# A change to a kernel

A Trainium2 kernel in Tile. Each change is traced through the code before it is run; then its result is given, and at the end why.

## The inputs

From the reference program:

~~~python
D_MODEL = 2048
BATCH = 1
SEQ = 256
DEPTH = 1
HEAD_DIM = 128
A_HEADS = 4
MOBA_BLOCK = 256
MOBA_TOPK = 3
MOBA_Q_CHUNK = 64
B_HEADS = 4
FOX_Q_BLOCK = 128
CONV_CH = 512
CONV_WIDTH = 31
D_Q_HEADS = 8
D_KV_HEADS = 2
D_HEAD_DIM = 64
WINDOW = 128
N_BUCKETS = 32
MAX_DISTANCE = 1024
N_BIAS_HEADS = A_HEADS + D_Q_HEADS
N_BRANCHES = 4
D_FF = -(-8 * D_MODEL // (3 * 256)) * 256
RMS_EPS = 1e-6
LN_EPS = 1e-5
A_W = A_HEADS * HEAD_DIM
B_W = B_HEADS * HEAD_DIM
D_QW = D_Q_HEADS * D_HEAD_DIM
D_KVW = D_KV_HEADS * D_HEAD_DIM
IN_SPLITS = (A_W, A_W, A_W, B_W, B_W, B_W, B_HEADS, 2 * CONV_CH, D_QW, D_KVW, D_KVW, N_BRANCHES * D_MODEL)
IN_OFFSETS = tuple(int(v) for v in np.cumsum(IN_SPLITS)[:-1])
IN_W = int(sum(IN_SPLITS))
kernel_name = 'hybrid_gated_moba_fox_conformer_swa'
_drawn_inputs = setup_inputs
def setup_inputs(seed: int = 0) -> dict:
    key = jax.random.key(seed)
    ks = jax.random.split(key, 24)
    d = D_MODEL
    return {
        'x': _normal(ks[0], (BATCH, SEQ, d), 1.0),
        'c': _normal(ks[1], (BATCH, d), 1.0),
        'rel_bias': _normal(ks[2], (N_BUCKETS, N_BIAS_HEADS), 0.5),
        'w_mod': _normal(ks[3], (DEPTH, d, 6 * d), 0.5 * d ** -0.5),
        'b_mod': _normal(ks[4], (DEPTH, 6 * d), 0.02),
        'mix_norm_pre': 1.0 + _normal(ks[5], (DEPTH, d), 0.05),
        'mix_norm_post': 1.0 + _normal(ks[6], (DEPTH, d), 0.05),
        'w_in': _normal(ks[7], (DEPTH, d, IN_W), d ** -0.5),
        'fox_bias': jax.random.uniform(ks[8], (DEPTH, B_HEADS), jnp.float32, minval=1.0, maxval=4.0),
        'conv_w': _normal(ks[9], (DEPTH, CONV_WIDTH, CONV_CH), CONV_WIDTH ** -0.5),
        'conv_b': _normal(ks[10], (DEPTH, CONV_CH), 0.02),
        'conv_ln_g': 1.0 + _normal(ks[11], (DEPTH, CONV_CH), 0.05),
        'conv_ln_b': _normal(ks[12], (DEPTH, CONV_CH), 0.02),
        'sinks': _normal(ks[13], (DEPTH, D_Q_HEADS), 1.0),
        'w_branch_a': _normal(ks[14], (DEPTH, A_W, d), A_W ** -0.5),
        'w_branch_b': _normal(ks[15], (DEPTH, B_W, d), B_W ** -0.5),
        'w_branch_c': _normal(ks[16], (DEPTH, CONV_CH, d), CONV_CH ** -0.5),
        'w_branch_d': _normal(ks[17], (DEPTH, D_QW, d), D_QW ** -0.5),
        'w_out': _normal(ks[18], (DEPTH, d, d), d ** -0.5),
        'ffn_norm_pre': 1.0 + _normal(ks[19], (DEPTH, d), 0.05),
        'ffn_norm_post': 1.0 + _normal(ks[20], (DEPTH, d), 0.05),
        'w_ffn_gate': _normal(ks[21], (DEPTH, d, D_FF), d ** -0.5),
        'w_ffn_up': _normal(ks[22], (DEPTH, d, D_FF), d ** -0.5),
        'w_ffn_down': _normal(ks[23], (DEPTH, D_FF, d), D_FF ** -0.5),
    }
def setup_inputs(seed=0):
    import zlib
    import numpy as np
    out = dict(_drawn_inputs(seed))
    spreads = {}
    factors = {'mix_norm_pre': 3.018,
     'mix_norm_post': 3.629,
     'conv_b': 7.81,
     'conv_ln_g': 5.115,
     'conv_ln_b': 27.658,
     'sinks': 22.089,
     'ffn_norm_pre': 2.962,
     'ffn_norm_post': 4.12}
    for name, (base, spread) in spreads.items():
        noise = np.random.default_rng([zlib.crc32(name.encode()), seed]).standard_normal(out[name].shape)
        drawn = base * np.exp(spread * noise) if base else spread * noise
        out[name] = __import__('jax').numpy.asarray(drawn.astype(out[name].dtype))
    for name, factor in factors.items():
        out[name] = (out[name] * factor).astype(out[name].dtype)
    return out
~~~

## The kernel

This version passes the check below. Parts that the changes do not touch are left out, as marked.

~~~python
from contextlib import ExitStack
import numpy as np
import concourse.bass as bass
import concourse.bacc as bacc
import concourse.tile as tile
from concourse import mybir
from concourse.bass_utils import run_bass_kernel_spmd
F32 = mybir.dt.float32
F32R = mybir.dt.float32r
AF = mybir.ActivationFunctionType
ALU = mybir.AluOpType
PSUM = bass.MemoryType.PSUM
DRAM = bass.MemoryType.DRAM
P = 128
T = 256
D = 2048
KD = D // P
FF = 5632
KF = FF // P
NF = FF // 512
RMS_EPS = 1e-6
LN_EPS = 1e-5
TAPS = 31
NEG = -3.0e38
NRAW = 4
NSPLIT = 5
NSLOT = 30
STAGES = ((0, 1), (1, 3), (3, 6), (6, 10), (10, 16))
EARLY_GATES = 5
LAG = 2
LEAD = 2
HOP = 3
POOLS = (2,3,0,0,0)
LEADS = (0, 0, 0, 0, 0)
HEADS = (1, 1, 1, 1, 1)
MAXBG = 2
BUDGET = 1.0
CUT = 0
F_FIRST = 4
F_EARLY = 14
POOL_BACK = 28
POOL_EVERY = 2
ORDER = (2, 0, 1, 3)
PROJ = ("cg", "ca", "dkv", "aq", "ak", "av", "bq", "bk", "bv", "dq")
def _tiles(w):
    k, n = w.shape
    return np.ascontiguousarray(w.reshape(k // P, P, n // 512, 512).transpose(2, 1, 0, 3))
def _cols(v):
    return np.ascontiguousarray(v.reshape(-1, P).T)
def layout(i):
    w_in = np.asarray(i["w_in"])[0]
    off = np.cumsum([0, 512, 512, 512, 512, 512, 512, 4, 1024, 512, 128, 128])
    aq, ak, av, bq, bk, bv, bf, cu, dq, dk, dv, gl = off.tolist()
    hp = np.concatenate([np.concatenate([np.arange(64) + 64 * c, np.arange(64) + 64 * (c + 4)]) for c in range(4)])
    a = {}
    starts = {"cg": cu + 512, "ca": cu, "aq": aq, "ak": ak, "av": av, "bq": bq, "bk": bk, "bv": bv}
    mats = []
    for n in PROJ:
        if n == "dkv":
            continue
        cols = dq + hp if n == "dq" else np.arange(starts[n], starts[n] + 512)
        mats.append(w_in[:, cols])
    for b in ORDER:
        for j in range(4):
            s = gl + 2048 * b + 512 * j
            mats.append(w_in[:, s:s + 512])
    a["w_in"] = np.ascontiguousarray(np.stack(mats).reshape(25, KD, P, 512).transpose(0, 2, 1, 3))
    kv = np.concatenate([np.arange(dk, dk + 128), np.arange(dv, dv + 128), np.arange(bf, bf + 4)])
    a["w_kv"] = np.ascontiguousarray(w_in[:, kv].reshape(KD, P, 260).transpose(1, 0, 2))
    br = [np.asarray(i["w_branch_" + n])[0] for n in "abc"] + [np.asarray(i["w_branch_d"])[0][hp]]
    a["w_br"] = np.stack([_tiles(w) for w in br])
    a["w_out"] = _tiles(np.asarray(i["w_out"])[0])
    a["w_gate"] = _tiles(np.asarray(i["w_ffn_gate"])[0])
    a["w_up"] = _tiles(np.asarray(i["w_ffn_up"])[0])
# ... lines 75 to 87 left out
    a["k_tri"] = np.triu(np.ones((P, P), f))
    a["k_sel"] = np.repeat(np.eye(4, dtype=f)[:, :, None], T, axis=2).reshape(4, 1024)
    dist = 255 - np.arange(384)
    limits = np.array([16, 21, 27, 35, 46, 59, 77, 99, 128, 166, 216])
    dd = np.maximum(dist, 0)
    bucket = np.where(dd < 16, dd, 15 + (dd[:, None] >= limits).sum(1))
    hot = np.zeros((32, 384), f)
    hot[bucket, np.arange(384)] = 1.0
# ... lines 96 to 101 left out
class Kernel:
    def __init__(self, ctx, tc, a, out):
        self.tc, self.nc, self.a, self.out = tc, tc.nc, a, out
        pool = lambda name, bufs, **k: ctx.enter_context(tc.tile_pool(name=name, bufs=bufs, **k))
# ... lines 106 to 114 left out
        self.units, self.subs = [], []
# ... lines 116 to 118 left out
    def name(self, s):
        self.count += 1
        return f"{s}_{self.count}"
    def slot(self, dt=F32):
        return self.slotp.tile([P, 1024], dt, name=self.name("slot"), tag="slot")
    def small(self):
        return self.smallp.tile([P, 512], F32, name=self.name("ps"), tag="ps")
    def stat(self, n):
        return self.statp.tile([P, n], F32, name=self.name("st"), tag="st")
    def fixed(self, n, dt=F32):
        return self.const.tile([P, n], dt, name=self.name("cst"))
    def const_in(self, key, eng=None):
        src = self.a[key]
        t = self.const.tile(list(src.shape), F32, name="in_" + key)
        (eng or self.nc.gpsimd).dma_start(t, src)
        return t
    def row_in(self, dst, src, n):
        self.nc.gpsimd.dma_start(dst, bass.AP(tensor=src.tensor, offset=src.offset, ap=[[0, P], [1, n]]))
    def unit(self, ap, nk, n):
        self.units.append({"ap": ap, "n": nk * n, "subs": 0})
        return len(self.units) - 1
    def gemm(self, w, k0, k1, n, lhs, post, tail=0, head=0, spare=0):
        state = {}
        subs = []
        for ka in range(k0, k1, 4):
            kb = min(ka + 4, k1)
            u = self.unit(w[:, ka:kb], kb - ka, n)
            for k in range(ka, kb, 2):
                subs.append(self.sub(u, k, (k - ka) * n, n, min(2, kb - k)))
        self.subs += subs
        last = len(subs) - 1
        groups = [subs[:head]] if head else []
        groups += [[x] for x in subs[head:len(subs) - tail]]
        groups += [subs[-tail:]] if tail else []
        for x in subs[:spare]:
            x["spare"] = True
        for g in groups:
            g[0]["events"] = ev = []
            order = [(0, 1)] if len(g) == 1 else [(0,), (1,)]
            for ts in order:
                for x in g:
                    ev.append(self.event(x, ts, state, k0, k1, n, lhs, post, x is subs[-1]))
    def sub(self, u, k, off, n, nk):
        self.units[u]["subs"] += 1
        return {"kind": "w", "u": u, "off": off, "n": n, "k": k, "nk": nk, "spare": False}
    def event(self, s, ts, state, k0, k1, n, lhs, post, last):
        def run():
            self.gemm_pe(s, ts, state, k0, k1, n, lhs)
            if last:
                post(state["acc"], ts)
            if 1 in ts:
                s["wh"] = s["wl"] = None
                self.ahead -= not s["spare"]
        return run
    def first_event(self, s, i, post):
        def run():
            acc = [self.small(), self.small()]
            wh, wl = (s[n].rearrange("p (k n) -> p k n", k=2)[:, i] for n in ("wh", "wl"))
            xh, xl = self.lhs_h(0)
            for t in range(2):
                for m, (x, w) in enumerate(((xh, wh), (xh, wl), (xl, wh))):
                    self.nc.tensor.matmul(acc[t], lhsT=x[:, t * P:(t + 1) * P], rhs=w, start=m == 0, stop=m == 2)
            post(acc, (0, 1))
            if i == 1:
                s["wh"] = s["wl"] = None
                self.ahead -= 1
        return run
    def gemm_pe(self, s, ts, state, k0, k1, n, lhs):
        nc = self.nc
        k = s["k"]
        if k == k0 and 0 in ts:
            state["acc"] = [self.small(), self.small()]
        acc = state["acc"]
        wh = s["wh"].rearrange("p (k n) -> p k n", k=s["nk"])
        wl = s["wl"].rearrange("p (k n) -> p k n", k=s["nk"])
        for i in range(s["nk"]):
            xh, xl = lhs(k + i)
            for t in ts:
                for m, (x, w) in enumerate(((xh, wh), (xh, wl), (xl, wh))):
                    nc.tensor.matmul(acc[t][:, :n], lhsT=x[:, t * P:(t + 1) * P], rhs=w[:, i, :],
                                     start=(k + i == k0 and m == 0), stop=(k + i == k1 - 1 and m == 2))
    def mod(self, idx, tail):
        u = self.unit(self.a["w_mod"][idx], 1, D)
        self.units[u]["subs"] = 1
        self.subs.append({"kind": "m", "u": u, "idx": idx, "tail": tail})
    def load(self, u):
        if u < len(self.units):
            d = self.units[u]
            raw = self.rawp.tile([P, 2048], F32, name=self.name("raw"), tag="raw")
            dst = raw[:, :d["n"]].rearrange("p (k n) -> p k n", k=d["ap"].shape[1])
            self.nc.sync.dma_start(dst, d["ap"])
            d["raw"], d["left"] = raw, d["subs"]
    def split(self, q):
        if q >= len(self.subs):
            return
        nc, s = self.nc, self.subs[q]
        d = self.units[s["u"]]
        raw = d["raw"]
        if s["kind"] == "m":
            nc.vector.tensor_tensor_reduce(raw, raw, self.c_act, scale=1.0, scalar=0.0, op0=ALU.mult, op1=ALU.add,
                                           accum_out=self.mcol[:, s["idx"]:s["idx"] + 1])
            if s["tail"]:
                s["tail"]()
        else:
            n = s["nk"] * s["n"]
            if s["spare"]:
                wh, wl = self.slot(F32R), self.slot(F32R)
            else:
                wh = self.splitp.tile([P, 1024], F32R, name=self.name("wh"), tag="wh")
                wl = self.splitp.tile([P, 1024], F32R, name=self.name("wl"), tag="wl")
                self.ahead += 1
            r = raw[:, s["off"]:s["off"] + n]
            nc.scalar.activation(wh[:, :n], r, AF.Copy)
            eng = nc.gpsimd if s.get("pool") else nc.vector
            eng.tensor_tensor(wl[:, :n], r, wh[:, :n].bitcast(F32), op=ALU.subtract)
            s["wh"], s["wl"] = wh[:, :n], wl[:, :n]
        d["left"] -= 1
        if d["left"] == 0:
            self.load(s["u"] + NRAW)
    def drive(self):
        for q, s in enumerate(self.subs):
            if s["kind"] == "m":
                self.fill()
                continue
            for ev in s.get("events", ()):
                self.fill()
                self.step()
                ev()
            if "post" in s:
                s["post"]()
        while self.bg or self.queue:
            self.step()
    def fill(self):
        while self.nxt < len(self.subs):
            s = self.subs[self.nxt]
            if s["kind"] == "w" and not s["spare"] and self.ahead >= NSPLIT:
                return
            self.split(self.nxt)
            self.nxt += 1
    def spawn(self, g, wait=0):
        self.bg.append([g, wait])
    def step(self):
        spent = 0.0
        while self.queue and sum(len(i) > 2 for i in self.bg) < MAXBG:
            self.bg.append([self.queue.pop(0), 0, True])
        for item in list(self.bg):
            if item[1] > 0:
                item[1] -= 1
                continue
            if spent >= BUDGET:
                continue
            try:
                item[1], cost = next(item[0])
                item[1] -= 1
                spent += cost
            except StopIteration:
                self.bg.remove(item)
    def hilo(self, hi, lo, src, scale=None):
        nc = self.nc
        if scale is None:
            nc.scalar.activation(hi, src, AF.Copy)
            nc.vector.tensor_tensor(lo, src, hi.bitcast(F32), op=ALU.subtract)
        else:
            nc.scalar.activation(hi, src, AF.Copy, scale=scale)
            nc.vector.scalar_tensor_tensor(lo, src, scale, hi.bitcast(F32), op0=ALU.mult, op1=ALU.subtract)
    def rstd(self, sums, width, eps):
        nc = self.nc
        n = sums.shape[-1]
        r = self.stat(1)
        if n > 1:
            nc.vector.reduce_sum(r, sums, axis=mybir.AxisListType.X)
        else:
            nc.vector.tensor_copy(r, sums)
        nc.vector.tensor_scalar(r, r, 1.0 / width, eps, op0=ALU.mult, op1=ALU.add)
        nc.scalar.activation(r, r, AF.Sqrt)
        o = self.stat(1)
        nc.vector.reciprocal(o, r)
        return o
    def setup(self):
        nc = self.nc
        self.c_col = self.fixed(KD)
        nc.sync.dma_start(self.c_col, self.a["c"])
        self.ident = self.const_in("k_ident", nc.sync)
        self.x = {}
        self.load_x(0)
# ... lines 304 to 308 left out
        at = 0
# ... lines 310 to 320 left out
        nc.scalar.activation(self.c_col, self.c_col, AF.Silu)
        nc.scalar.activation(self.stat(1), self.ones[:, 0:1], AF.Sqrt)
    def load_x(self, t):
        for h in range(2):
            self.x[t, h] = s = self.slot()
            self.nc.sync.dma_start(s, self.a["x"][t * P:(t + 1) * P, h * 1024:(h + 1) * 1024])
    def c_rows(self, h):
        nc = self.nc
        diag = self.hrp.tile([P, 4, P], F32, name=self.name("hr"), tag="hr")
        ps = self.small()
        for k in range(4):
            nc.vector.tensor_scalar(diag[:, k], self.ident, self.c_col[:, 4 * h + k:4 * h + k + 1], None, op0=ALU.mult)
            nc.tensor.matmul(ps[:, k * P:(k + 1) * P], lhsT=self.ones, rhs=diag[:, k], start=True, stop=True)
        return lambda: nc.vector.tensor_copy(self.c_act[:, h * 512:(h + 1) * 512], ps)
    def setup_late(self):
        nc = self.nc
# ... lines 337 to 343 left out
        nc.vector.memset(tab[:32, :13], 0.0)
        nc.gpsimd.dma_start(tab[:32, :12], self.a["rel_bias"])
        nc.gpsimd.dma_start(tab[:32, 512:896], self.a["k_hot"])
        mask = self.slot()
        nc.gpsimd.dma_start(mask[:13, :384], self.a["k_mask"])
        yield 8, 0.0
        ps = self.small()
        nc.tensor.matmul(ps[:13, :384], lhsT=tab[:32, :13], rhs=tab[:32, 512:896], start=True, stop=True)
        yield 1, 0.0
        nc.vector.tensor_tensor(mask[:13, 512:896], ps[:13, :384], mask[:13, :384], op=ALU.add)
        self.rvec = self.dramp.tile([13, 384], F32, name="rvec")
        nc.gpsimd.dma_start(self.rvec, mask[:13, 512:896])
    def bias_tile(self, h0, n):
        s = self.slot()
        v = s[:, :n * 256].rearrange("p (h k) -> p h k", h=n)
        r = self.rvec[:, :]
        self.nc.gpsimd.dma_start(v, bass.AP(tensor=r.tensor, offset=r.offset + h0 * 384, ap=[[1, P], [384, n], [1, 256]]))
        return v
    def sumsq(self, srcs):
        n = len(srcs)
        st = self.stat(n)
        for i, s in enumerate(srcs):
            junk = self.small()
            w = s.shape[-1]
            self.nc.scalar.activation(junk[:, :w], s, AF.Square, accum_out=st[:, i:i + 1])
        return st
    def x_start(self):
        nc = self.nc
        self.xnT = [None] * 4
        self.xpair = 0
        chunks = lambda t: [self.x[t, h][:, s * 512:(s + 1) * 512] for h in range(2) for s in range(2)]
        self.dr = self.slot()[:, :2 * P].rearrange("p (t q) -> p t q", t=2)
        def diag(t, st):
            nc.vector.tensor_scalar(self.dr[:, t], self.ident, self.rstd(st, D, RMS_EPS), None, op0=ALU.mult)
        copies = [self.c_rows(h) for h in range(2)]
        st = self.sumsq(chunks(0))
        copies[0]()
        copies.append(self.c_rows(2))
        copies[1]()
        copies.append(self.c_rows(3))
        copies[2]()
        copies[3]()
        diag(0, st)
        self.split(self.nxt)
        self.nxt += 1
        diag(1, self.sumsq(chunks(1)))
        self.x_pair()
        self.x_pair()
    def x_pair(self):
        nc = self.nc
        p = self.xpair
        if p == 8:
            return
        self.xpair += 1
        ps = self.small().rearrange("p (c t) -> p c t", c=2)
        for c in range(2):
            k = 2 * p + c
            for t in range(2):
                nc.tensor.matmul(ps[:, c, t * P:(t + 1) * P], lhsT=self.x[t, k // 8][:, (k % 8) * P:(k % 8 + 1) * P],
                                 rhs=self.dr[:, t], start=True, stop=True)
        if p % 2 == 0:
            self.xnT[p // 2] = self.slot().rearrange("p (c t) -> p c t", c=4)
        nc.scalar.activation(self.xnT[p // 2][:, (p % 2) * 2:(p % 2) * 2 + 2], ps, AF.Copy)
        if p % 4 == 3:
            self.x.pop((0, p // 4))
            self.x.pop((1, p // 4))
        if p == 7:
            self.dr = None
    def mod_chunk(self, n, k):
        nc = self.nc
        sh, sc = (k, KD + k) if n == "m" else (3 * KD + k, 4 * KD + k)
        A, B = getattr(self, "A_" + n)[:, k:k + 1], getattr(self, "B_" + n)[:, k:k + 1]
        v = self.stat(1)
        nc.vector.tensor_scalar(v, self.mcol[:, sc:sc + 1], self.b_mod[:, sc:sc + 1], 1.0, op0=ALU.add, op1=ALU.add)
        nc.vector.tensor_tensor(A, v, getattr(self, "norm_" + n)[:, k:k + 1], op=ALU.mult)
        nc.vector.tensor_tensor(B, self.mcol[:, sh:sh + 1], self.b_mod[:, sh:sh + 1], op=ALU.add)
        if n == "f":
            return
        if k % 4 == 0:
            self.hT.append(tuple(self.slot(F32R).rearrange("p (c t) -> p c t", c=4) for _ in range(2)))
        if k % 2:
            self.x_pair()
        hraw = self.hrp.tile([P, T], F32, name=self.name("hr"), tag="hr")
        nc.vector.tensor_scalar(hraw, self.xnT[k // 4][:, k % 4], A, B, op0=ALU.mult, op1=ALU.add)
        hi, lo = self.hT[k // 4]
        self.hilo(hi[:, k % 4], lo[:, k % 4], hraw)
        if k % 4 == 3:
            self.xnT[k // 4] = None
    def lhs_h(self, k):
        hi, lo = self.hT[k // 4]
        return hi[:, k % 4], lo[:, k % 4]
    def proj_post(self, name, n, first, last):
        def post(acc, ts):
            nc = self.nc
            gate = last and name[0] == "g"
            if first:
                self.part[name] = self.slot()[:, :2 * n].rearrange("p (t n) -> p t n", t=2)
                for t in ts:
                    nc.scalar.activation(self.part[name][:, t], acc[t][:, :n], AF.Tanh if gate else AF.Copy,
                                         scale=0.5 if gate else 1.0)
            else:
                tmp = self.slot()[:, :2 * n].rearrange("p (t n) -> p t n", t=2)
                for t in ts:
                    nc.scalar.activation(tmp[:, t], acc[t][:, :n], AF.Copy)
                nc.gpsimd.tensor_tensor(self.part[name], self.part[name], tmp, op=ALU.add)
                if gate:
                    self.spawn(self.late_tanh(self.part[name]), HOP)
            if last:
                self.done_proj(name)
        return post
    def late_tanh(self, v):
        self.nc.scalar.activation(v, v, AF.Tanh, scale=0.5)
        yield 1, 0.0
    def done_proj(self, name):
        self.ready.add(name)
        for key, need, fn in self.waiting[:]:
            if need <= self.ready:
                self.waiting.remove((key, need, fn))
                self.queue.append(fn())
    def conv(self):
        nc = self.nc
        g, a = self.part.pop("cg"), self.part.pop("ca")
        nc.scalar.activation(g, g, AF.Tanh, scale=0.5)
        yield 1, 0.0
# ... lines 468 to 499 left out
        ps = self.small()
# ... lines 501 to 510 left out
        ps = self.small()
# ... lines 512 to 524 left out
        hi, lo = (self.slot(F32R).rearrange("p (c t) -> p c t", c=4) for _ in range(2))
# ... lines 526 to 529 left out
    def flip(self, v):
        step, size = v.ap[-1]
        return bass.AP(tensor=v.tensor, offset=v.offset + (size - 1) * step, ap=list(v.ap)[:-1] + [[-step, size]])
    def feature_major(self, src, n, scale, flip=False):
        nc = self.nc
        dst = self.slot()[:, :n * T].rearrange("p (c t) -> p c t", c=n)
# ... lines 536 to 549 left out
    def softmax_probs(self, heads, logits, bias, sink):
        nc = self.nc
        res = {}
        for t in (1, 0):
            L = 256 if t else 128
# ... lines 555 to 598 left out
        ps = self.small().rearrange("p (h q) -> p h q", h=4)
# ... lines 600 to 605 left out
    def values(self, ps, h, vsrc, c0, n, pt, b):
        nc = self.nc
        pt0, pt1 = pt
        v = lambda s: vsrc[:, s, c0:c0 + n]
        nc.tensor.matmul(ps[b:b + n, :P], lhsT=v(0), rhs=pt0[:, h, :P], start=True, stop=True)
        nc.tensor.matmul(ps[b:b + n, P:], lhsT=v(0), rhs=pt0[:, h, P:], start=True, stop=False)
        nc.tensor.matmul(ps[b:b + n, P:], lhsT=v(1), rhs=pt1[:, h], start=False, stop=True)
    def branch_out(self, i, emit):
        hi, lo = (self.slot(F32R).rearrange("p (c t) -> p c t", c=4) for _ in range(2))
        for c0 in (0, 2):
            ps = self.small().rearrange("p (c t) -> p c t", c=2)
            for c in range(2):
                emit(ps[:, c], c0 + c)
            yield 1, 0.0
            self.hilo(hi[:, c0:c0 + 2], lo[:, c0:c0 + 2], ps)
            yield 1, 0.6
        yield HOP, 0.0
        self.branch[i] = (hi, lo)
    def attn_a(self):
        nc = self.nc
        bias = self.bias_tile(0, 4)
        qT = yield from self.feature_major(self.part.pop("aq"), 4, P ** -0.5, True)
        kT = yield from self.feature_major(self.part.pop("ak"), 4, 1.0)
        def logits(ps, h, t, L):
            nc.tensor.matmul(ps, lhsT=qT[:, h, t * P:(t + 1) * P], rhs=kT[:, h, :L], start=True, stop=True)
        pt = yield from self.softmax_probs(4, logits, lambda h: bias[:, h], None)
        v = self.part.pop("av")
        yield from self.branch_out(0, lambda ps, h: self.values(ps, h, v, h * P, P, pt, 0))
# ... lines 634 to 643 left out
        nc.scalar.activation(u, u, AF.Exp, scale=-1.0)
        nc.scalar.activation(w, u, AF.Ln, bias=1.0)
# ... lines 646 to 653 left out
        bias = self.bias_tile(12, 1)
        yield HOP, 0.8
        ps = self.small()
# ... lines 657 to 666 left out
        def logits(ps, h, t, L):
            nc.tensor.matmul(ps, lhsT=qT[:, h, t * P:(t + 1) * P], rhs=kT[:, h, :L], start=True, stop=False)
            nc.tensor.matmul(ps, lhsT=sel[:, h, :P], rhs=neg[:, :L], start=False, stop=False)
            nc.tensor.matmul(ps, lhsT=cum[:, t * P:(t + 1) * P], rhs=sel[:, h, :L], start=False, stop=True)
# ... lines 671 to 682 left out
            def logits(ps, h, t, L):
                nc.tensor.matmul(ps, lhsT=qT[64 * g:64 * g + 64, h, t * P:(t + 1) * P],
                                 rhs=kT[64 * g:64 * g + 64, 0, :L], start=True, stop=True)
            pt = yield from self.softmax_probs(4, logits, lambda h: bias[:, h], self.sinks[:, 4 * g:4 * g + 4])
            pts.append(pt)
        def emit(ps, c):
            for g in range(2):
                self.values(ps, c, kv, P + 64 * g, 64, pts[g], 64 * g)
        yield from self.branch_out(3, emit)
    def y_post(self, j, n, i):
        def post(acc, ts):
            nc = self.nc
            g = self.part.pop(f"g{j}{i}")
            if n == 0:
                self.y[j] = self.slot().rearrange("p (t n) -> p t n", t=2)
                for t in range(2):
                    nc.vector.scalar_tensor_tensor(self.y[j][:, t], g[:, t], 1.0, acc[t], op0=ALU.add, op1=ALU.mult)
                return
            for t in range(2):
                nc.vector.scalar_tensor_tensor(g[:, t], g[:, t], 1.0, acc[t], op0=ALU.add, op1=ALU.mult)
            for t in range(2):
                nc.vector.tensor_tensor(self.y[j][:, t], self.y[j][:, t], g[:, t], op=ALU.add)
            if n == 3:
                self.spawn(self.to_lhs(self.y.pop(j), self.yT, 0.5), LEAD)
        return post
    def to_lhs(self, src, dst, scale):
        nc = self.nc
        hi, lo = (self.slot(F32R).rearrange("p (c t) -> p c t", c=4) for _ in range(2))
        dst.append((hi, lo))
        for c0 in (0, 2):
            ps = self.small().rearrange("p (c t) -> p c t", c=2)
            for c in range(2):
                for t in range(2):
                    nc.tensor.transpose(ps[:, c, t * P:(t + 1) * P], src[:, t, (c0 + c) * P:(c0 + c + 1) * P], self.ident)
            yield 1, 0.0
            self.hilo(hi[:, c0:c0 + 2], lo[:, c0:c0 + 2], ps, scale)
            yield 1, 0.6
    def gt_tail(self, n, k):
# ... lines 721 to 725 left out
        if k % 4 == 0:
            self.diag = self.hrp.tile([P, 4, P], F32, name=self.name("hr"), tag="hr")
        nc.vector.tensor_scalar(self.diag[:, k % 4], self.ident, v, None, op0=ALU.mult)
        if k % 8 == 0:
            self.gg[n].append(self.slot())
        if k % 4 == 3:
            self.spawn(self.gt_rows(self.gg[n][k // 8][:, (k % 8 - 3) * P:(k % 8 + 1) * P], self.diag), 5)
    def gt_rows(self, dst, diag):
        nc = self.nc
        ps = self.small()
        for i in range(4):
            nc.tensor.matmul(ps[:, i * P:(i + 1) * P], lhsT=self.ones, rhs=diag[:, i], start=True, stop=True)
        yield 1, 0.0
        nc.scalar.activation(dst, ps, AF.Copy)
    def norm_post(self, n, j):
        def post(acc, ts):
            nc = self.nc
            if j == 0:
                self.zs = [self.statp.tile([P, 4], F32, name=self.name("zs"), tag="zs") for _ in range(2)]
                self.zg = {}
                self.dummy = self.stat(1)
                nc.scalar.activation(self.dummy, self.ones[:, 0:1], AF.Sqrt)
            for t in ts:
                if j % 2 == 0:
                    self.zg[t, j // 2] = self.slot()
                junk = self.small()
                nc.scalar.activation(junk, acc[t], AF.Square, accum_out=self.zs[t][:, j:j + 1])
                nc.vector.tensor_tensor(self.zg[t, j // 2][:, (j % 2) * 512:(j % 2) * 512 + 512], acc[t],
                                        self.gg[n][j // 2][:, (j % 2) * 512:(j % 2) * 512 + 512], op=ALU.mult)
            if j == 3:
                if 1 in ts:
                    self.gg[n] = []
                for t in ts:
                    if n == "m":
                        self.residual_m(t)
                    else:
                        self.residual_f(t)
        return post
    def prefetch_x(self):
        self.xr = {}
        for t in range(2):
            for h in range(2):
                s = self.slot()
                self.nc.gpsimd.dma_start(s, self.a["x"][t * P:(t + 1) * P, h * 1024:(h + 1) * 1024])
                self.xr[t, h] = s
    def residual_m(self, t):
        nc = self.nc
        if t == 0:
            self.x2 = self.dramp.tile([T, D], F32, name="x2")
            self.xn = {}
        else:
            self.yT = []
            self.hT = [tuple(self.slot(F32R).rearrange("p (c t) -> p c t", c=4) for _ in range(2)) for _ in range(4)]
            self.hT_half(0, 0)
            self.hT_half(0, 1)
        r = self.rstd(self.zs[t], D, RMS_EPS)
        st = self.stat(2)
        for h in range(2):
            z, x = self.zg.pop((t, h)), self.xr[t, h]
            nc.vector.scalar_tensor_tensor(x, z, r, x, op0=ALU.mult, op1=ALU.add)
            nc.scalar.activation(z, x, AF.Square, accum_out=st[:, h:h + 1])
            self.xn[t, h] = z
        r2 = self.rstd(st, D, RMS_EPS)
        for h in range(2):
            nc.vector.tensor_scalar(self.xn[t, h], self.xr[t, h], r2, None, op0=ALU.mult)
            nc.gpsimd.dma_start(self.x2[t * P:(t + 1) * P, h * 1024:(h + 1) * 1024], self.xr.pop((t, h)))
    def hT_half(self, t, h):
        nc = self.nc
        for c in (2 * h, 2 * h + 1):
            ps = self.small().rearrange("p (c t) -> p c t", c=4)
            raw = self.hrp.tile([P, 4, P], F32, name=self.name("hr"), tag="hr")
            for i in range(4):
                k = 4 * c + i
                nc.tensor.transpose(ps[:, i], self.xn[t, h][:, (k % 8) * P:(k % 8 + 1) * P], self.ident)
            for i in range(4):
                k = 4 * c + i
                nc.vector.tensor_scalar(raw[:, i], ps[:, i], self.A_f[:, k:k + 1], self.B_f[:, k:k + 1],
                                        op0=ALU.mult, op1=ALU.add)
            hi, lo = self.hT[c]
            self.hilo(hi[:, :, t * P:(t + 1) * P], lo[:, :, t * P:(t + 1) * P], raw)
        self.xn.pop((t, h))
    def residual_f(self, t):
        nc = self.nc
        if t:
            self.uT = []
        r = self.rstd(self.zs[t], D, RMS_EPS)
        for h in range(2):
            z, x = self.zg.pop((t, h)), self.xr.pop((t, h))
            for q in range(2):
                v = slice(q * 512, q * 512 + 512)
                nc.vector.scalar_tensor_tensor(x[:, v], z[:, v], r, x[:, v], op0=ALU.mult, op1=ALU.add)
                nc.sync.dma_start(self.out[t * P:(t + 1) * P, h * 1024 + q * 512:h * 1024 + q * 512 + 512], x[:, v])
    def prefetch_x2(self):
        self.xr = {}
        for t in range(2):
            for h in range(2):
                s = self.slot()
                self.nc.gpsimd.dma_start(s, self.x2[t * P:(t + 1) * P, h * 1024:(h + 1) * 1024])
                self.xr[t, h] = s
    def ffn_gate_post(self, f):
        def post(acc, ts):
            self.silu = self.slot().rearrange("p (t n) -> p t n", t=2)
            for t in ts:
                self.nc.scalar.activation(self.silu[:, t], acc[t], AF.Silu)
        return post
    def ffn_up_post(self, f):
        def post(acc, ts):
            u, self.silu = self.silu, None
            for t in range(2):
                self.nc.vector.tensor_tensor(u[:, t], u[:, t], acc[t], op=ALU.mult)
            if f == NF - 1:
                self.hT = []
            self.spawn(self.to_lhs(u, self.uT, None), LEAD)
        return post
    def lhs_f(self, k):
        if k == 0:
            self.first_k += 1
            if self.first_k == 2:
                self.hT_half(1, 0)
                self.hT_half(1, 1)
        return self.lhs_h(k)
    def lhs_of(self, attr):
        def lhs(k):
            hi, lo = getattr(self, attr)[k // 4]
            return hi[:, k % 4], lo[:, k % 4]
        return lhs
    def plan(self):
        a = self.a
        self.hT, self.part, self.ready = [], {}, set()
        self.first_k = 0
        self.branch, self.y, self.yT, self.uT = {}, {}, [], []
        self.gg = {"m": [], "f": []}
        self.waiting = [("c", {"cg", "ca"}, self.conv), ("a", {"aq", "ak", "av"}, self.attn_a),
                        ("b", {"bq", "bk", "bv", "dkv"}, self.attn_b),
                        ("d", {"dq", "dkv", "bv"}, self.attn_d)]
        widx = {}
        for n in PROJ:
            if n != "dkv":
                widx[n] = len(widx)
        names = list(PROJ)
        gates = [f"g{j}{b}" for b in ORDER for j in range(4)]
        for n in gates:
            widx[n] = len(widx)
        def w_tile(n, k0, k1, first, last):
            width = 260 if n == "dkv" else 512
            w = a["w_kv"] if n == "dkv" else a["w_in"][widx[n]]
            self.gemm(w, k0, k1, width, self.lhs_h, self.proj_post(n, width, first, last))
        def m_chunk(n, k):
            sh, sc = (k, KD + k) if n == "m" else (3 * KD + k, 4 * KD + k)
            self.mod(sc, None)
            self.mod(sh, lambda: self.mod_chunk(n, k))
        def gt(n, k):
            self.mod((2 if n == "m" else 5) * KD + k, lambda: self.gt_tail(n, k))
        def mix(ws, ms, lead=0, head=0):
            groups_w, groups_m = [], []
            for lst, fns in ((groups_w, ws), (groups_m, ms)):
                for fn in fns:
                    n0, u0 = len(self.subs), len(self.units)
                    fn()
                    by = {}
                    for s in self.subs[n0:]:
                        by.setdefault(s["u"], []).append(s)
                    lst += [(self.units[u], by[u]) for u in sorted(by)]
                    del self.subs[n0:]
                    del self.units[u0:]
            W, M = max(len(groups_w) - lead, 1), len(groups_m)
            mi = 0
            for wi in range(len(groups_w)):
                self.place(groups_w[wi])
                if wi + 1 < head:
                    continue
                while mi < M and mi * W < (wi + 1) * M:
                    self.place(groups_m[mi])
                    mi += 1
            while mi < M:
                self.place(groups_m[mi])
                mi += 1
        group = names + gates[:EARLY_GATES]
        def first_chunk(ns):
            u = self.unit(a["w_in"][widx[ns[0]]:widx[ns[0]] + len(ns), :, 0].rearrange("w p n -> p w n"), len(ns), 512)
            for i in range(0, len(ns), 2):
                s = self.sub(u, 0, i * 512, 512, 2)
                s["events"] = [self.first_event(s, j, self.proj_post(ns[i + j], 512, True, False)) for j in range(2)]
                self.subs.append(s)
        def two_chunks(ns, k0, last):
            src = a["w_in"][widx[ns[0]]:widx[ns[0]] + len(ns), :, k0:k0 + 2]
            u = self.unit(src.rearrange("w p k n -> p w (k n)"), len(ns), 1024)
            for i, n in enumerate(ns):
                s = self.sub(u, k0, i * 1024, 512, 2)
                post = self.proj_post(n, 512, False, last)
                s["events"] = [self.event(s, (0, 1), {}, k0, k0 + 2, 512, self.lhs_h, post, True)]
                self.subs.append(s)
        m_chunk("m", 0)
        wide = [n for n in group if n != "dkv"]
        for si, (k0, k1) in enumerate(STAGES):
            nxt = STAGES[si + 1] if si + 1 < len(STAGES) else (0, 0)
            ws = [lambda n=n: w_tile(n, k0, k1, k0 == 0, k1 == KD) for n in group]
            if si == 0:
                ws = [lambda i=i: first_chunk(wide[i:i + 4]) for i in range(0, len(wide), 4)]
                ws.append(lambda: w_tile("dkv", 0, 1, True, False))
            elif k1 - k0 == 2:
                ws = [lambda i=i: two_chunks(wide[i:i + 2], k0, k1 == KD) for i in range(0, len(wide), 2)]
                ws.insert(1, lambda: w_tile("dkv", k0, k1, False, k1 == KD))
            ms = [lambda k=k: m_chunk("m", k) for k in range(*nxt)]
            if not ms:
                ms = [lambda k=k: m_chunk("f", k) for k in range(F_FIRST)]
            at = len(self.subs)
            mix(ws, ms, LEADS[si], HEADS[si])
            if POOLS[si]:
                self.pool_range(at, len(self.subs), POOLS[si])
        pool0 = len(self.subs) - POOL_BACK
        def full(n):
            return lambda: w_tile(n, 0, KD, True, True)
        def y_tile(n, j):
            def lhs(k):
                i = ORDER[n]
                while i not in self.branch:
                    self.step()
                hi, lo = self.branch[i]
                return hi[:, k], lo[:, k]
            return lambda: self.gemm(a["w_br"][ORDER[n], j], 0, 4, 512, lhs, self.y_post(j, n, ORDER[n]))
        seq = [full(n) for n in gates[EARLY_GATES:]]
        for n in range(3):
            for j in range(4):
                seq.insert(min(LAG + 8 * n + 2 * j, len(seq)), y_tile(n, j))
        mix(seq[:CUT], [])
        mix(seq[CUT:], [lambda k=k: m_chunk("f", k) for k in range(F_FIRST, F_EARLY)] + [lambda k=k: gt("m", k) for k in range(KD)])
        mix([y_tile(3, j) for j in range(4)], [])
        lhs_y = self.lhs_of("yT")
        def out_tile(n):
            self.gemm(a["w_out"][n], 0, KD, 512, lhs_y, self.norm_post("m", n), tail=4 * (n == 3))
            if n == 1:
                self.subs[-1]["post"] = self.prefetch_x
        mix([lambda n=n: out_tile(n) for n in range(4)], [lambda k=k: m_chunk("f", k) for k in range(F_EARLY, KD)], 5)
        self.pool_range(pool0, len(self.subs), POOL_EVERY)
        def ffn(f):
            self.gemm(a["w_gate"][f], 0, KD, 512, self.lhs_f if f == 0 else self.lhs_h, self.ffn_gate_post(f),
                      head=4 * (f == 0), spare=4 * (f == 0))
            self.gemm(a["w_up"][f], 0, KD, 512, self.lhs_h, self.ffn_up_post(f))
        ffn(0)
        mix([lambda f=f: ffn(f) for f in range(1, 8)], [lambda k=k: gt("f", k) for k in range(KD)])
        for f in range(8, NF):
            ffn(f)
        lhs_u = self.lhs_of("uT")
        def down(n):
            self.gemm(a["w_down"][n], 0, KF, 512, lhs_u, self.norm_post("f", n), tail=4 * (n == 3))
        for n in range(4):
            down(n)
        self.subs[-12]["post"] = self.prefetch_x2
    def pool_range(self, a, b, every):
        w = [s for s in self.subs[a:b] if s["kind"] == "w"]
        for s in w[::every]:
            s["pool"] = True
    def place(self, g):
        u, subs = g
        self.units.append(u)
        for s in subs:
            s["u"] = len(self.units) - 1
            self.subs.append(s)
def build(tc, a, out):
    with ExitStack() as ctx:
        k = Kernel(ctx, tc, a, out)
        k.plan()
        k.setup()
        k.x_start()
        k.spawn(k.setup_late(), 4)
        k.drive()
def kernel(**inputs):
    arrays = layout(inputs)
    nc = bacc.Bacc("TRN2", target_bir_lowering=False, num_devices=1)
    feeds, a = {}, {}
    for n, v in arrays.items():
        feeds[f"in_{n}_dram"] = v
        a[n] = nc.dram_tensor(f"in_{n}_dram", v.shape, mybir.dt.from_np(v.dtype), kind="ExternalInput").ap()
    out = nc.dram_tensor("out_0_dram", (T, D), F32, kind="ExternalOutput").ap()
    with tile.TileContext(nc) as tc:
        build(tc, a, out)
    r = run_bass_kernel_spmd(nc, [feeds], core_ids=[0])
    return r.results[0]["out_0_dram"].reshape(1, T, D)
~~~

## The check

Each version is built for the chip and then run in the instruction-level simulator with its race detector on. The run must end, and the outputs must be finite and agree with the reference within bounds. A version can fail by a data race, a semaphore race, a deadlock, NaN or inf, wrong values, a read of memory that it has not written, or a refusal by the build. The simulator fills memory that was never written with NaN and refuses most reads of bytes that still belong to an earlier tile. Tile gives a tile its slot at its first write; tiles of one tag take their slots in the order in which the code first writes them, while other ready work may be reordered; a deadlock over slots is found when the kernel is built.

## Change 1, to the kernel above

~~~diff
--- before.py
+++ after.py
@@ -30,12 +30,17 @@
 LAG = 2
 LEAD = 2
 HOP = 3
-POOLS = (2,3,0,0,0)
+POOLS = (2, 4, 0, 0, 0)
 LEADS = (0, 0, 0, 0, 0)
 HEADS = (1, 1, 1, 1, 1)
 MAXBG = 2
 BUDGET = 1.0
 CUT = 0
+TAIL_M = 7
+HEAD_F = 8
+GATES_F = ((5, 2), (6, 2), (7, 2))
+POOL_F = 2
+LATE_K = 4
 F_FIRST = 4
 F_EARLY = 14
 POOL_BACK = 28
@@ -150,7 +155,7 @@
         groups = [subs[:head]] if head else []
         groups += [[x] for x in subs[head:len(subs) - tail]]
         groups += [subs[-tail:]] if tail else []
-        for x in subs[:spare]:
+        for x in subs[:spare] if spare > 0 else subs[len(subs) + spare:]:
             x["spare"] = True
         for g in groups:
             g[0]["events"] = ev = []
@@ -251,6 +256,8 @@
     def fill(self):
         while self.nxt < len(self.subs):
             s = self.subs[self.nxt]
+            if s.get("gate") and not s["gate"]():
+                return
             if s["kind"] == "w" and not s["spare"] and self.ahead >= NSPLIT:
                 return
             self.split(self.nxt)
@@ -372,9 +379,9 @@
         self.xnT = [None] * 4
         self.xpair = 0
         chunks = lambda t: [self.x[t, h][:, s * 512:(s + 1) * 512] for h in range(2) for s in range(2)]
-        self.dr = self.slot()[:, :2 * P].rearrange("p (t q) -> p t q", t=2)
         def diag(t, st):
-            nc.vector.tensor_scalar(self.dr[:, t], self.ident, self.rstd(st, D, RMS_EPS), None, op0=ALU.mult)
+            nc.vector.tensor_scalar(self.diags[:, t], self.ident, self.rstd(st, D, RMS_EPS), None, op0=ALU.mult)
+        self.diags = self.slot()[:, :2 * P].rearrange("p (t q) -> p t q", t=2)
         copies = [self.c_rows(h) for h in range(2)]
         st = self.sumsq(chunks(0))
         copies[0]()
@@ -400,7 +407,7 @@
             k = 2 * p + c
             for t in range(2):
                 nc.tensor.matmul(ps[:, c, t * P:(t + 1) * P], lhsT=self.x[t, k // 8][:, (k % 8) * P:(k % 8 + 1) * P],
-                                 rhs=self.dr[:, t], start=True, stop=True)
+                                 rhs=self.diags[:, t], start=True, stop=True)
         if p % 2 == 0:
             self.xnT[p // 2] = self.slot().rearrange("p (c t) -> p c t", c=4)
         nc.scalar.activation(self.xnT[p // 2][:, (p % 2) * 2:(p % 2) * 2 + 2], ps, AF.Copy)
@@ -408,7 +415,7 @@
             self.x.pop((0, p // 4))
             self.x.pop((1, p // 4))
         if p == 7:
-            self.dr = None
+            self.diags = None
     def mod_chunk(self, n, k):
         nc = self.nc
         sh, sc = (k, KD + k) if n == "m" else (3 * KD + k, 4 * KD + k)
@@ -779,16 +786,20 @@
             self.hT_half(0, 0)
             self.hT_half(0, 1)
         r = self.rstd(self.zs[t], D, RMS_EPS)
-        st = self.stat(2)
+        st = self.stat(4)
         for h in range(2):
             z, x = self.zg.pop((t, h)), self.xr[t, h]
             nc.vector.scalar_tensor_tensor(x, z, r, x, op0=ALU.mult, op1=ALU.add)
-            nc.scalar.activation(z, x, AF.Square, accum_out=st[:, h:h + 1])
-            self.xn[t, h] = z
-        r2 = self.rstd(st, D, RMS_EPS)
+            for q in range(2):
+                junk = self.small()
+                nc.scalar.activation(junk, x[:, q * 512:q * 512 + 512], AF.Square,
+                                     accum_out=st[:, 2 * h + q:2 * h + q + 1])
+            nc.gpsimd.dma_start(self.x2[t * P:(t + 1) * P, h * 1024:(h + 1) * 1024], x)
+        self.xd[t] = z[:, :P]
+        nc.vector.tensor_scalar(self.xd[t], self.ident, self.rstd(st, D, RMS_EPS), None, op0=ALU.mult)
         for h in range(2):
-            nc.vector.tensor_scalar(self.xn[t, h], self.xr[t, h], r2, None, op0=ALU.mult)
-            nc.gpsimd.dma_start(self.x2[t * P:(t + 1) * P, h * 1024:(h + 1) * 1024], self.xr.pop((t, h)))
+            self.xn[t, h] = self.xr.pop((t, h))
+        self.x2_done += 1
     def hT_half(self, t, h):
         nc = self.nc
         for c in (2 * h, 2 * h + 1):
@@ -796,14 +807,22 @@
             raw = self.hrp.tile([P, 4, P], F32, name=self.name("hr"), tag="hr")
             for i in range(4):
                 k = 4 * c + i
-                nc.tensor.transpose(ps[:, i], self.xn[t, h][:, (k % 8) * P:(k % 8 + 1) * P], self.ident)
+                nc.tensor.matmul(ps[:, i], lhsT=self.xn[t, h][:, (k % 8) * P:(k % 8 + 1) * P], rhs=self.xd[t],
+                                 start=True, stop=True)
             for i in range(4):
                 k = 4 * c + i
-                nc.vector.tensor_scalar(raw[:, i], ps[:, i], self.A_f[:, k:k + 1], self.B_f[:, k:k + 1],
-                                        op0=ALU.mult, op1=ALU.add)
-            hi, lo = self.hT[c]
-            self.hilo(hi[:, :, t * P:(t + 1) * P], lo[:, :, t * P:(t + 1) * P], raw)
+                if c % 2:
+                    nc.scalar.activation(raw[:, i], ps[:, i], AF.Identity, scale=self.A_f[:, k:k + 1],
+                                         bias=self.B_f[:, k:k + 1])
+                else:
+                    nc.vector.tensor_scalar(raw[:, i], ps[:, i], self.A_f[:, k:k + 1], self.B_f[:, k:k + 1],
+                                            op0=ALU.mult, op1=ALU.add)
+            hi, lo = (v[:, :, t * P:(t + 1) * P] for v in self.hT[c])
+            nc.scalar.activation(hi, raw, AF.Copy)
+            (nc.gpsimd if c % 2 else nc.vector).tensor_tensor(lo, raw, hi.bitcast(F32), op=ALU.subtract)
         self.xn.pop((t, h))
+        if h:
+            self.xd[t] = None
     def residual_f(self, t):
         nc = self.nc
         if t:
@@ -824,7 +843,8 @@
                 self.xr[t, h] = s
     def ffn_gate_post(self, f):
         def post(acc, ts):
-            self.silu = self.slot().rearrange("p (t n) -> p t n", t=2)
+            if 0 in ts:
+                self.silu = self.slot().rearrange("p (t n) -> p t n", t=2)
             for t in ts:
                 self.nc.scalar.activation(self.silu[:, t], acc[t], AF.Silu)
         return post
@@ -838,11 +858,10 @@
             self.spawn(self.to_lhs(u, self.uT, None), LEAD)
         return post
     def lhs_f(self, k):
-        if k == 0:
-            self.first_k += 1
-            if self.first_k == 2:
-                self.hT_half(1, 0)
-                self.hT_half(1, 1)
+        if k == LATE_K and self.first_k == 0:
+            self.first_k = 1
+            self.hT_half(1, 0)
+            self.hT_half(1, 1)
         return self.lhs_h(k)
     def lhs_of(self, attr):
         def lhs(k):
@@ -852,7 +871,7 @@
     def plan(self):
         a = self.a
         self.hT, self.part, self.ready = [], {}, set()
-        self.first_k = 0
+        self.first_k, self.x2_done, self.xd = 0, 0, {}
         self.branch, self.y, self.yT, self.uT = {}, {}, [], []
         self.gg = {"m": [], "f": []}
         self.waiting = [("c", {"cg", "ca"}, self.conv), ("a", {"aq", "ak", "av"}, self.attn_a),
@@ -953,16 +972,22 @@
         mix([y_tile(3, j) for j in range(4)], [])
         lhs_y = self.lhs_of("yT")
         def out_tile(n):
-            self.gemm(a["w_out"][n], 0, KD, 512, lhs_y, self.norm_post("m", n), tail=4 * (n == 3))
+            self.gemm(a["w_out"][n], 0, KD, 512, lhs_y, self.norm_post("m", n), tail=TAIL_M * (n == 3),
+                      spare=(5 - TAIL_M) * (n == 3))
             if n == 1:
                 self.subs[-1]["post"] = self.prefetch_x
         mix([lambda n=n: out_tile(n) for n in range(4)], [lambda k=k: m_chunk("f", k) for k in range(F_EARLY, KD)], 5)
         self.pool_range(pool0, len(self.subs), POOL_EVERY)
         def ffn(f):
             self.gemm(a["w_gate"][f], 0, KD, 512, self.lhs_f if f == 0 else self.lhs_h, self.ffn_gate_post(f),
-                      head=4 * (f == 0), spare=4 * (f == 0))
+                      head=HEAD_F * (f == 0))
             self.gemm(a["w_up"][f], 0, KD, 512, self.lhs_h, self.ffn_up_post(f))
+        at = len(self.subs)
         ffn(0)
+        for i, need in GATES_F:
+            self.subs[at + i]["gate"] = lambda need=need: self.x2_done >= need
+            self.subs[at + i]["spare"] = True
+        self.pool_range(at, at + 8, POOL_F)
         mix([lambda f=f: ffn(f) for f in range(1, 8)], [lambda k=k: gt("f", k) for k in range(KD)])
         for f in range(8, NF):
             ffn(f)
~~~

### Trace

1. The diff, hunk by hunk.
   - Constants: `POOLS` goes from (2,3,…) to (2,4,…); `TAIL_M`, `HEAD_F`, `GATES_F`, `POOL_F` and `LATE_K` are new.
   - `gemm`: a negative `spare` marks the last subs; `spare` picks tag "slot" over "wh"/"wl".
   - `fill`: a sub may carry a gate that stops look-ahead.
   - `x_start`, `x_pair`: `self.dr` becomes `self.diags`, one slot.
   - `residual_m`: squares go to PSUM junk, `st` has 4 columns, a diagonal `xd[t]` lies in `z[:, :P]`, x is stored earlier, `xn` is unscaled x.
   - `hT_half`: the transpose becomes a matmul with `xd[t]`; odd c uses the scalar engine and GpSimd.
   - `ffn_gate_post`, `lhs_f`: silu is made only for t 0; the late half is emitted at k 4.
   - `plan`: counters, the tail of 7, the head of 8, gates and pool marks.

2. Does the slice mark wrong subs for ordinary gemms? With `spare=0` it is `subs[len(subs) + 0:]`, empty. `out_tile(0..2)` give (5-7)*0 = 0, also empty. `out_tile(3)` gives -2: of 8 subs (16 k, two each), subs 6 and 7 are spare. This closes.

3. The tail group of `out_tile(3)`. Groups are [sub 0], then subs 1..7. Sub 0 runs with ts (0,1), so `state["acc"]` exists and both banks are started. The tail's t=0 pass needs all seven splits before any release. Subs 1..5 are non-spare, five against `NSPLIT = 5`; 6 and 7 take slots.
   Before the first tail event, sub 0 has done `self.ahead -= not s["spare"]`, so `fill` reaches sub 5 with ahead 5, splits 6 and 7 without the limit, and stops at ffn sub 0. The mods among them do not count. W = 16-5 = 11 and M = 4, so the last mod goes in at wi 8 (3*11 = 33 < 36), before the tail. Look-ahead is sufficient.

4. The gate: can a needed sub remain unsplit? In the t=1 pass, releases by subs 1..5 let `fill` split ffn subs 0..4, the last before the sixth event. Before the seventh, ffn sub 5 meets `x2_done >= 2` false and `fill` returns. The last post runs `residual_m(1)`, whose last line makes `x2_done` 2. The first ffn event's `fill` then splits 5, 6 and 7 as spares; sub 8 stops on ahead 5. All eight have `wh` before use. `ffn(0)` is not passed through `mix`, so `self.subs[at + i]` names gate subs 5..7. Raw buffers: sub 5 shares a unit with sub 4 and holds one raw during the gate, but no earlier sub waits for that raw. No cycle.

5. Are there 30 slots' worth? During the tail: yT 8, xr 4, gg 2, zg 4, spare 4, in all 22. Old hT and branch tiles have had their last accesses by then. Inside `residual_m(1)` the new hT takes 8; yT, gg and the tail spares have only earlier readers, so they can be freed. Live then: hT 8, xr 4, zg[1,*] 2, the z under xd[0] 1, that is 15. Adding six for ffn spares and one for silu gives 22. The pool's real size lies in left-out `__init__`; with `NSLOT = 30` there is room.

6. `residual_m`, values. Each h: x = z*r + x, then two squares of 512 columns into `st[:, 2*h+q]`, columns 0..3, all written before `reduce_sum`. The junk tile is [P, 512] fp32, one bank, which the scalar engine may write. `z` after the loop is zg[t,1]; its last read is the h=1 `scalar_tensor_tensor`, then the diagonal is written over 128 columns. That is a write after a read of a tracked tile, and Tile orders it. Columns beyond 128 are not read again. x is not written after its DMA, so the early store to `x2` holds the final x. Is `x2` made? At t 0, before the loop.

7. `hT_half` with matmul. lhsT is x [128 tokens, 128 features], rhs is diag(r2); the Trainium skill's TensorE page gives `lhsT.T @ rhs`, so the output is features by tokens, each column scaled by its token's r2. This equals the old transpose of scaled x. Both operands are F32, output 128 columns at offset i*128 in one bank; each matmul starts and stops itself, so nothing accumulates across the first-matmul clearing of the bank.
   `xd[0]` is written in `residual_m(0)` and read in `hT_half(0, h)` from `residual_m(1)`; it becomes None only after h=1. `xn[0,*]` is set at the end of `residual_m(0)`. For t=1, both are set before the ffn events. Order closes.

8. Operands of the odd-c path. The scalar engine reads PSUM and writes SBUF `raw`, with [128,1] scale and bias; the Trainium skill's ScalarE page allows per-partition pointers for both and computes func(scale*in + bias). GpSimd reads `raw` and `hi`, both SBUF, and writes `lo`, SBUF, so its ban on PSUM is respected. `A_f` columns up to 15 are written by mods split before the tail (step 3).

9. The head of 8. t=0 pass: subs 0, 1 read k 0..3; at sub 2, k=4, `first_k == 0` calls `hT_half(1, 0)` and `hT_half(1, 1)`, filling columns 128..255 of all four hT pairs. Does any t=1 matmul precede them? No: order is [(0,), (1,)], and t=1 begins after k 15 of t=0. In the t=1 pass `first_k` is 1, so no repeat. acc[1] is first written after the four `hT_half` banks; those are released by their own evacuations, which do not need acc[1]. acc[0] stays open in its own bank.

10. `ffn_gate_post` is now called with (0,) and then (1,). A new silu tile on the second call would lose t 0; `if 0 in ts` prevents that. Both halves are written before `ffn_up_post` reads `u[:, t]`. Suspicion closed.

11. The rename: printed readers of `self.dr` are `x_start` and `x_pair`, all changed; `gt_tail` uses `self.diag`, a distinct name. Partly left-out functions are not guessed at. `x_start` assigns `diags` before `diag` is called. The pool marks only move subtractions of SBUF operands to GpSimd: with `POOL_F = 2`, subs 0, 2, 4 and 6. The flag is read in `split`, which runs after planning, as is `spare`; decrement and increment of `ahead` see the same value.

12. Statistics: `st` [P,4] has the size that `sumsq` already uses for four chunks; live count in `residual_m` (r, st, two in `rstd`) is unchanged. `prefetch_x2` assigns a new `xr` after the old entries were popped into `xn`, and `x2` is fully stored by four DMAs that Tile orders before the reads.

13. Weighing. No fault was found. The riskiest new access is the t=1 read of hT columns 128..255, closed by `if k == LATE_K and self.first_k == 0` inside the t=0 pass; next is the seven-sub tail, closed by five split buffers plus two spares. What remains uncertain is pool sizes in `__init__`. The forecast is a pass.

Verdict before the run: it passes the check (chance of passing: 84 in 100).

### Result

The version passed the check.

## Why change 1 passed

A near version read memory that it had not written, or went out of bounds:

~~~text
RuntimeError: Attempt to read data for sbuf tensor slot_1469_7141 (id: 1159) accessed memory that's potentially conflicting with
  - slot_1285_6202 (line 128, 
~~~

From that version to this one:

~~~diff
--- before.py
+++ after.py
@@ -844,5 +844,6 @@
     def ffn_gate_post(self, f):
         def post(acc, ts):
-            self.silu = self.slot().rearrange("p (t n) -> p t n", t=2)
+            if 0 in ts:
+                self.silu = self.slot().rearrange("p (t n) -> p t n", t=2)
             for t in ts:
                 self.nc.scalar.activation(self.silu[:, t], acc[t], AF.Silu)
~~~

The easiest place to break is the gate post of `ffn(0)`. `head=HEAD_F * (f == 0)` makes a head of 8, which is all eight subs of that gemm, so `order` is [(0,), (1,)] and the last sub calls `post` twice, first with (0,) and then with (1,). In the earlier kernel the head was 4, so the last sub stood alone, ran with (0, 1) and called `post` once.

`if 0 in ts:` makes the slot only on the first call. The second call writes `self.silu[:, 1]` of the same tile, and `ffn_up_post` then finds both halves written when it reads `u[:, t]` for t in range(2).

The near version differs only in that guard. There the second call makes a new slot and writes half 1 alone, so half 0 is read without a write under that tile. Its message reports a read of one slot tile conflicting with an earlier slot tile. Beside the tile names it gives line 128 for the earlier tile, which is the `tile()` call inside `slot()` that all slot tiles share, so it does not point at the reader. As the guard is all that differs, the tile read is the new silu tile. The deciding rule comes from the code and from the check's refusal of bytes that belong to an earlier tile.

On a chip. No chip run of this version is shown, and a pass in the simulator leaves that open.

The trace in hindsight. The forecast was right. Step 10 decided it: the post runs with (0,) and then (1,), and `if 0 in ts` keeps one tile. The near run confirms the loss that step predicted.

Step 11 has a false sentence: "The pool marks only move subtractions of SBUF operands to GpSimd". `POOLS` going from 3 to 4 in the second stage makes `w[::every]` mark every fourth weight sub instead of every third, so some subtractions go back to the vector engine. Both engines take these SBUF operands, so the verdict stands.

Step 13 ranked the hT columns and the tail above the silu tile, where the near version failed. Step 5's room rested on the left-out `__init__`; the pass settles that this version builds with its pools.

To carry over. When a grouping constant grows until it covers a gemm's last sub, count how often and with which `ts` its post runs, and check that a tile made in that post is made once and fully written before its reader.
